# A change to a kernel

A Trainium2 kernel in raw Bass. Each change is traced through the code before it is run; then its result is given, and at the end why.

## The inputs

From the reference program:

~~~python
D_MODEL = 1024
BATCH = 1
SEQ = 256
DEPTH = 2
CHUNK = 64
D_HEAD = 64
QBLOCK = 128
ROPE_THETA = 10000.0
EPS = 1e-6
A_HEADS = 4
A_DV = 2 * D_HEAD
B_HEADS = 8
B_LOOKBACK = 8
B_BAND = (B_LOOKBACK + 1) * CHUNK
B_MAX_REL = 256
B_REL_SIZE = CHUNK + B_MAX_REL
C_HEADS = 4
C_DV = 2 * D_HEAD
N_BRANCH = 3
D_FF = 2816
A_QK = A_HEADS * 2 * D_HEAD
A_V = A_HEADS * A_DV
B_QKV = B_HEADS * D_HEAD
C_QK = C_HEADS * D_HEAD
C_V = C_HEADS * C_DV
SPLITS = (A_QK, A_QK, A_V, B_QKV, B_QKV, B_QKV, C_QK, C_QK, C_V, C_V, N_BRANCH * D_MODEL)
IN_COLS = sum(SPLITS)
DEPTH_2 = 1
GRID_W = 64
CTX_LEN = 256
D_MIX = D_MODEL
F_WIDTH = D_MIX // 4
N_FGROUPS = 4
FGROUP_DIM = F_WIDTH // N_FGROUPS
SSD_WIDTH = D_MIX - F_WIDTH
SSD_HEAD_DIM = 64
SSD_HEADS = SSD_WIDTH // SSD_HEAD_DIM
SSD_GROUPS = 4
HEADS_PER_GROUP = SSD_HEADS // SSD_GROUPS
D_STATE = 128
BC_WIDTH = SSD_GROUPS * D_STATE
CONV_DIM = SSD_WIDTH + 2 * BC_WIDTH
D_CONV = 7
CHUNK_2 = 128
XBC_OFF = F_WIDTH + SSD_WIDTH
def setup_inputs(seed=0):
    out = dict(first_inputs(seed))
    for name, value in second_inputs(seed + 1).items():
        if name != "x":
            out[name + "_2"] = value
    return out
def setup_inputs(seed=0):
    import zlib
    import numpy as np
    out = dict(_drawn_inputs(seed))
    spreads = {}
    factors = {'ffn1_norm': 3.332,
     'a_q_norm': 4.504,
     'a_k_norm': 4.52,
     'a_lambda_q1': 4.159,
     'a_subln': 4.328,
     'b_q_norm': 8.0,
     'b_k_norm': 8.0,
     'c_out_norm': 16.975,
     'ffn2_norm': 4.953,
     'b_ada_2': 13.679,
     'g_post_mix_2': 23.712,
     'g_post_ffn_2': 23.832,
     'conv_b_2': 46.529,
     'd_skip_2': 46.222,
     'g_ssd_2': 23.336,
     'a_lambda_q2': 3.685,
     'b_rel_bias': 3.731,
     'ctx_2': 8.0,
     'c_ctx_2': 7.156,
     'g_pre_mix_2': 7.481,
     'g_pre_ffn_2': 6.224,
     'a_log_2': 3.793}
    for name, (base, spread) in spreads.items():
        noise = np.random.default_rng([zlib.crc32(name.encode()), seed]).standard_normal(out[name].shape)
        drawn = base * np.exp(spread * noise) if base else spread * noise
        out[name] = __import__('jax').numpy.asarray(drawn.astype(out[name].dtype))
    for name, factor in factors.items():
        out[name] = (out[name] * factor).astype(out[name].dtype)
    return out
~~~

## The kernel

This version passes the check below. Parts that the changes do not touch are left out, as marked.

~~~python
import math
from contextlib import ExitStack
import numpy as np
import concourse.bass as bass
from concourse import mybir
F32 = mybir.dt.float32
F32R = mybir.dt.float32r
ALU = mybir.AluOpType
ACT = mybir.ActivationFunctionType
AX = mybir.AxisListType
P = 128
D = 1024
KT = D // P
S = 256
ST = S // P
DEPTH = 2
# ... lines 17 to 21 left out
BLK = 16
SLAB = BLK * P
PART = SLAB // 2
# ... lines 25 to 32 left out
LAYER_SLABS = FFN20 + FFN_SLABS
WIN20 = 0
WIN2_SLABS = 12
WOUT20 = WIN20 + WIN2_SLABS
# ... lines 37 to 39 left out
NS = 5
BLOCK2_0 = DEPTH * LAYER_SLABS
# ... lines 42 to 46 left out
FFN_AT = (0, FFN20, LAYER_SLABS, LAYER_SLABS + FFN20, BLOCK2_0 + FFN30)
# ... lines 48 to 51 left out
ORDER = (("dt", 0), ("conv", 0), ("uz", 0), ("uz", 1), ("conv", 1), ("conv", 2), ("conv", 3), ("conv", 4), ("conv", 5),
         ("conv", 6), ("conv", 7), ("conv", 8), ("uz", 2), ("conv", 9), ("conv", 10), ("conv", 11), ("uz", 3), ("conv", 12),
         ("conv", 13), ("uz", 4), ("uz", 5), ("uz", 6), ("uz", 7))
# ... lines 55 to 60 stand in the diff
    after = {}
    for f in range(len(FFN_AT)):
        for i in range(1, FI):
            if ada_of(f, i) is not None:
                after[FFN_AT[f] + 3 * i - 1] = (True, ada_of(f, i))
            if ctx_of(f, i) is not None:
                after[FFN_AT[f] + 3 * i - 1] = (False, CTX0 + ctx_of(f, i))
# ... lines 68 to 73 left out
STREAM = weight_stream()
PLACE = {g: i for i, (is_ada, g) in enumerate(STREAM) if not is_ada}
ADA_PLACE = {a: i for i, (is_ada, a) in enumerate(STREAM) if is_ada}
SPLITS = {g: sum(1 for h in PLACE if PLACE[h] <= PLACE[g] and PLACE[h] % NS == PLACE[g] % NS) for g in PLACE}
# ... lines 78 to 84 left out
        self.eng, self.sem, self.n = eng, sem, 0
    def done(self, ins):
        self.n += 1
        ins.then_inc(self.sem, 1)
        self.eng.wait_ge(self.sem, self.n)
# ... lines 90 to 104 left out
TAPS = 7
# ... lines 106 to 109 left out
NCONV = 14
# ... lines 111 to 115 left out
def build_program(nc, t):
# ... lines 117 to 120 left out
    def sb(name, shape, dtype=F32):
        size = 4 * int(np.prod(shape[1:]))
        base[0] += (size + 31) // 32 * 32
        return at(name, shape, dtype, base[0] - (size + 31) // 32 * 32)
# ... lines 125 to 129 left out
    raw = sb("raw", [P, NS, SLAB])
    wlo = at("wlo", [P, NS, SLAB], F32R, ring0)
    whi = sb("whi", [P, NS, SLAB], F32R)
    xT = sb("xT", [P, KT, S])
    gains_all = sb("gains_all", [P, 3 * DEPTH * KT])
    hhi0 = operand_base()
    hhi = sb("hhi", [P, KT, S], F32R)
    hlo = sb("hlo", [P, KT, S], F32R)
    ident = sb("ident", [P, P])
    ones = sb("ones", [P, P])
    mods_raw = sb("mods_raw", [P, 2 * N_ADA, 2])
# ... lines 141 to 152 left out
    rscale = sb("rscale", [P, RB])
    g0 = operand_base()
    gate_sig = sb("gate_sig", [P, 3 * KT, S])
# ... lines 156 to 160 left out
    qkA = sb("qkA", [P, ST, 2, 512])
# ... lines 162 to 165 left out
    qkB = sb("qkB", [P, ST, 2, 512])
    y_b = at("y_b", [P, ST, 512], F32, b0)
    c0 = base[0]
    qkC = sb("qkC", [P, ST, 2, 256])
    t0 = base[0]
    tmp = sb("tmp", [P, 2, 1024])
# ... lines 172 to 175 left out
    hid_hi, hid_lo = ([at(f"hid_{part}{b}", [P, 2, S], F32R, at_b + 2048 * j) for b, at_b in enumerate((c0, base[0]))]
                      for j, part in enumerate(("hi", "lo")))
    qkT = sb("qkT", [P, 8, S])
    sqB = at("sqB", [P, 2, 1024], F32, base[0])
    pT = sb("pT", [P, 16, P])
# ... lines 181 to 185 left out
    h1hi = sb("h1hi", [P, KT, S], F32R)
    h1lo = sb("h1lo", [P, KT, S], F32R)
# ... lines 188 to 190 left out
    pv = sb("pv", [P, PVN])
    rope_cos = sb("rope_cos", [P, ST, HD])
    rope_sin = sb("rope_sin", [P, ST, HD])
    cosg = sb("cosg", [P, ST, 2, HD])
    sing = sb("sing", [P, ST, 2, HD])
    decay = sb("decay", [P, CH, S])
    small = sb("small", [P, 256])
    assert base[0] <= 229344, base[0]
    e0 = base[0]
    ctxT = sb("ctxT", [P, KT, S])
# ... lines 201 to 206 stand in the diff
                              for j, name in enumerate(("cvar", "crsq", "cstep", "crs")))
    spare = [g0]
    def over(name, shape, dtype=F32):
# ... lines 210 to 228 left out
    cpre = at("cpre", [P, 2, 512], F32, a0)
# ... lines 230 to 257 left out
    dtT = at("dtT", [P, S], F32, p0 + 8128)
# ... lines 259 to 275 left out
    ps = ctx.enter_context(nc.psum_tensor("ps", [P, 8, 512], F32))
    ps_flat = ps[:, :, :].rearrange("p b n -> p (b n)")
    def sem(name):
        return ctx.enter_context(nc.semaphore(name))
    landed = [sem(f"slab_landed{s}") for s in range(NS)]
    hi_done = [sem(f"slab_hi_done{s}") for s in range(NS)]
    lo_done = [sem(f"slab_lo_done{s}") for s in range(NS)]
    used = [sem(f"slab_used{s}") for s in range(NS)]
# ... lines 284 to 297 left out
        sem(n) for n in ("gate_scaled", "gate_evac", "sig_ready", "hid_ready", "hid_hi_ready", "hid_lo_ready"))
# ... lines 299 to 319 left out
        sem(n) for n in ("csq_ready", "csum_done", "cvar_ready", "crsq_ready", "crs_ready", "cnorm_ready", "cmod_ready"))
    hc_hi_ready, hc_lo_ready = sem("hc_hi_ready"), sem("hc_lo_ready")
    cpre_evac, cconv_low, cconv_sig, cconv_silu = (sem(n) for n in ("cpre_evac", "cconv_low", "cconv_sig", "cconv_silu"))
    ctok_done, ctok_ready = sem("ctok_done"), sem("ctok_ready")
# ... lines 324 to 329 stand in the diff
    dtT_ready, dt_tok_done = sem("dtT_ready"), sem("dt_tok_done")
    base_ready, conv_ready, conv_low, conv_sig, conv_silu = (
        sem(n) for n in ("base_ready", "conv_ready", "conv_low", "conv_sig", "conv_silu"))
# ... lines 333 to 340 left out
        sem(n) for n in ("cb_done", "seg_ready", "yoff_done", "yoff_ready", "y_done"))
# ... lines 342 to 348 left out
    def slab_used(eng, g):
        eng.wait_ge(used[PLACE[g] % NS], PLACE[g] // NS + 1)
    def ada_used(eng, count):
        for slot in range(NS):
            at_least(eng, used[slot], max([ADA_PLACE[a] // NS + 1 for a in range(count) if ADA_PLACE[a] % NS == slot] + [0]))
    def wait_chunk(eng, c):
        if c % 2 == 0 and c < 22:
            eng.wait_ge(proj2_done, c // 2 + 1)
        else:
            slab_used(eng, BLOCK2_0 + WIN20 + c // 2)
    def out_tile(k):
        return ps[:, 4 + k // 2, k % 2 * S:(k % 2 + 1) * S] if k < KT - 1 else ps[:, 0, 0:S]
# ... lines 361 to 364 left out
    def _(sp):
# ... lines 366 to 368 left out
        def load_part(g, c, signal):
            sp.dma_start(raw[:, g, c * PART:(c + 1) * PART], t["w"][g][:, c * PART:(c + 1) * PART]).then_inc(signal, 16)
# ... lines 371 to 379 left out
        def load(g):
            while loaded[0] <= PLACE[g]:
                i = loaded[0]
                slot, n = i % NS, i // NS
                if n > 0:
                    sp.wait_ge(used[slot], n)
                sp.dma_start(raw[:, slot, :], t["w"][i]).then_inc(landed[slot], 16)
                loaded[0] += 1
        for l in range(DEPTH):
            first = l * LAYER_SLABS
            for pos in range(LAYER_SLABS):
# ... lines 391 to 393 left out
                if l == 0 and pos == PROJ0 - 8:
                    for dst, src in ((ident, "ident"), (rope_cos, "rope_cos"), (rope_sin, "rope_sin"), (decay, "decay")):
# ... lines 396 to 402 left out
                if l == 0 and pos == FFN20 + 8:
                    for dst, src in ((ctxT, "ctx"), (pc, "pc")):
# ... lines 405 to 410 left out
        for pos in range(BLOCK2_SLABS):
            load(BLOCK2_0 + pos)
# ... lines 413 to 418 left out
    @block.gpsimd
    def _(pool):
        step = Steps(pool, pool_step)
# ... lines 422 to 428 stand in the diff
            form = "p (h d) -> p h d"
            return pool.tensor_tensor(out.rearrange(form, d=64), x.rearrange(form, d=64),
                                      w.unsqueeze(2).to_broadcast([P, NH, 64]), ALU.mult)
        for n in range(NF3):
# ... lines 433 to 436 left out
            if n == 2:
                pool.wait_ge(block2_landed, 16 * 2)
                for k in range(4):
                    v = ctxT[:, 2 * k:2 * k + 2, :]
# ... lines 441 to 445 left out
            if n == 3:
                pool.wait_ge(crs_ready, 1)
                for k in range(KT):
                    ins = pool.tensor_tensor(ctxT[:, k, :], ctxT[:, k, :], crs[:, :], ALU.mult)
                ins.then_inc(cnorm_ready, 1)
        for j in range(4):
            pool.wait_ge(hc_hi_ready, j + 1)
            c = slice(2 * j, 2 * j + 2)
            pool.tensor_tensor(hlo[:, c, :], ctxT[:, c, :], hhi[:, c, :].bitcast(F32), ALU.subtract).then_inc(hc_lo_ready, 1)
        cut_lo(CTX0)
        cut_lo(CTX0 + 1)
        for j in range(N_CTX):
            if j + 2 < N_CTX:
                cut_lo(CTX0 + j + 2)
            pool.wait_ge(cconv_sig, j + 1)
            for h in range(2):
                c = 2 * j + h
                if 1 <= c <= 10:
                    cols = slice(h * S, (h + 1) * S)
# ... lines 465 to 473 left out
        b2 = BLOCK2_0
        cut_lo(b2 + 2)
        pool.wait_ge(hx_lo_ready, 4)
        cut_lo(b2 + 3)
        cut_lo(b2 + 4)
# ... lines 479 to 482 left out
        for p in range(5, 10):
# ... lines 484 to 487 left out
            cut_lo(b2 + p)
        silu(10)
        cut_lo(b2 + 10)
# ... lines 491 to 503 left out
        for tt in range(ST):
# ... lines 505 to 507 left out
        for j in range(3):
            if j == 2:
                cut_lo(b2 + WOUT20 + 2)
# ... lines 511 to 513 left out
        cut_lo(b2 + WOUT20 + 3)
        cut_lo(b2 + FFN30)
# ... lines 516 to 523 left out
    def _(act):
        step = Steps(act, act_step)
        def cut_hi(g):
            if N_SLABS <= g < CTX0:
# ... lines 528 to 534 stand in the diff
                ins = act.activation(h1hi[:, k, :], xT[:, k, :], ACT.Identity, scale=gains_all[:, k:k + 1])
            ins.then_inc(h_hi_ready, 1)
        def first_part(g):
            act.wait_ge(part_landed[g], 16)
            act.activation(whi[:, g, 0:PART], raw[:, g, 0:PART], ACT.Copy).then_inc(part_hi, 1)
        def second_part(g):
            act.wait_ge(landed[g], 16)
            act.activation(whi[:, g, PART:SLAB], raw[:, g, PART:SLAB], ACT.Copy).then_inc(hi_done[g], 1)
# ... lines 543 to 563 left out
        def ffn(g0, f):
# ... lines 565 to 567 left out
            def hidden_hi(i):
# ... lines 569 to 571 left out
                act.activation(hid_hi[i % 2][:, :, :], t_hid[:, :], ACT.Copy).then_inc(hid_hi_ready, 1)
            def ctx_half(j):
                return slice(S if j == 0 else 0, S if j == N_CTX - 1 else 2 * S)
            def ctx_conv(i):
                bank = 6 - 2 * (i % 2)
                if ctx_of(f, i + 1) is not None:
                    cut_hi(CTX0 + ctx_of(f, i + 1))
                j = ctx_of(f, i)
                if j is not None:
                    cols = slice(0, S if j == N_CTX - 1 else 2 * S)
                    slab_used(act, CTX0 + j)
# ... lines 583 to 585 left out
                    act.activation(cpre[:, j % 2, cols], ps[:, bank, cols], ACT.Copy).then_inc(cpre_evac, 1)
# ... lines 587 to 592 left out
                if 0 <= i - 4 < N_CTX:
# ... lines 594 to 596 left out
                if i == 8:
                    act.wait_ge(csums_done, 1)
                    act.activation(tail_c, ps[:, bank, 0:48], ACT.Exp).then_inc(tail_ready, 1)
            def ctx_tokens(i):
                bank = 6 - 2 * (i % 2)
                j = i - 5
                if not 0 <= j < N_CTX:
                    return
                act.wait_ge(ctok_done, j + 1)
                for h in range(2):
                    c = 2 * j + h
                    if 1 <= c <= 10:
                        q = c - 1 if c <= XC else c - 1 - XC
                        dst = (cxs_tok if c <= XC else cb_tok)[:, :, q * P:(q + 1) * P]
                        ins = act.activation(dst, ps[:, bank, h * S:(h + 1) * S].rearrange("p (t n) -> p t n", n=P), ACT.Copy)
# ... lines 612 to 645 left out
        for l in range(DEPTH):
# ... lines 647 to 681 left out
            def evacuate(stage, dst, banks, first=2048):
                act.wait_ge(att_full, l * NATT + stage + 1)
                act.activation(dst, ps_flat[:, first:first + banks], ACT.Copy).then_inc(att_free, 1)
# ... lines 685 to 762 left out
            act.activation(yT_hi[:, 0:8, :], ps_flat[:, 2048:4096], ACT.Copy).then_inc(yT_hi_ready, 1)
# ... lines 764 to 771 left out
            act.activation(yT_hi[:, 8:12, :], ps_flat[:, 2048:3072], ACT.Copy).then_inc(yT_hi_ready, 1)
            cut_hi(m + 36)
            cut_hi(m + 37)
            for half in range(2):
                act.wait_ge(m_ready, 2 * l + half + 1)
                act.activation(m_hi[:, 4 * half:4 * half + 4, :], merged[:, 4 * half:4 * half + 4, :],
                               ACT.Copy).then_inc(m_hi_ready, 1)
# ... lines 779 to 788 left out
            if l == DEPTH - 1:
                act.wait_ge(cmod_ready, 1)
                slab_used(act, m - 1)
                for j in range(4):
                    c = slice(2 * j, 2 * j + 2)
                    act.activation(hhi[:, c, :], ctxT[:, c, :], ACT.Copy).then_inc(hc_hi_ready, 1)
            token_rsqrt(n + 2, S)
            ffn(m, 2 * l + 1)
        b2 = BLOCK2_0
# ... lines 798 to 801 left out
        cut_hi(b2 + 2)
# ... lines 803 to 805 left out
        cut_hi(b2 + 3)
        rsqrt2(0)
        cut_hi(b2 + 4)
        for j in range(4):
            for c in range(2):
                k = 2 * j + c
                act.wait_ge(gx_ready, k + 1)
                act.activation(hhi[:, k, :], gx[:, j % 2, c * S:(c + 1) * S], ACT.Identity,
                               bias=mods[:, k, 0:1]).then_inc(hx_hi_ready, 1)
        act.wait_ge(states_done, 1)
        for d in range(2):
            src = ps[:, 4 + 2 * d:6 + 2 * d, :].rearrange("p b (g n) -> p (b g) n", n=S)[:, :, 0:192]
            ins = act.activation(hstate[:, d, 0, :].rearrange("p (g n) -> p g n", n=192), src, ACT.Copy)
# ... lines 819 to 833 left out
        def tokens(q):
            act.wait_ge(tok_done, q + 1)
            dst = xs_tok[:, :, 2 * q * P:(2 * q + 2) * P] if q < 3 else b_tok[:, :, 2 * (q - 3) * P:(2 * q - 4) * P]
            act.activation(dst.rearrange("p t (c n) -> p c t n", n=P), ps[:, 6, :].rearrange("p (c t n) -> p c t n", t=ST, n=P),
                           ACT.Copy).then_inc(tok_ready, 1)
# ... lines 839 to 845 left out
        for c, (kind, j) in enumerate(ORDER):
            if c == 9:
                act.wait_ge(sums_done, 1)
# ... lines 849 to 855 stand in the diff
                    act.wait_ge(dft_done, 1)
                    act.activation(w1[:, :, :], ps_flat[:, 2048:3072], ACT.Copy).then_inc(dft_evac, 1)
                if c in (8, 10, 12, 15, 17):
# ... lines 859 to 867 left out
            else:
                wait_chunk(act, c)
                dst = u_t[:, j, :] if j < 2 else z_t[:, j - 2, :]
                act.activation(dst, ps[:, c % 4, 0:S], ACT.Copy).then_inc(uz_evac, 1)
                if c == 12:
                    tokens(2)
            if c == 7:
                act.wait_ge(dft_done, 2)
                act.activation(u_t[:, :, :], ps[:, 6, :], ACT.Copy).then_inc(dft_evac, 1)
            if c % 2 == 1 and 1 <= c // 2:
                cut_hi(b2 + c // 2 + 4)
# ... lines 879 to 881 left out
        cut_hi(b2 + WOUT20 + 3)
        z_sigmoid(1)
        z_sigmoid(2)
        slab_used(act, b2 + WOUT20 - 1)
        act.activation(hhi[:, 0:2, :], u_t[:, :, :], ACT.Copy).then_inc(ycat_hi_ready, 1)
# ... lines 887 to 890 left out
        for j in range(1, 4):
            act.wait_ge(y_normed, j)
            act.activation(hhi[:, 2 * j:2 * j + 2, :], z_t[:, 2 * j - 2:2 * j, :], ACT.Copy).then_inc(ycat_hi_ready, 1)
        cut_hi(b2 + FFN30)
# ... lines 895 to 898 left out
        for j in range(3):
            slab_used(act, b2 + WOUT20 + j)
# ... lines 901 to 905 left out
            if j == 0:
                cut_hi(b2 + FFN30 + 1)
# ... lines 908 to 911 left out
        slab_used(act, b2 + WOUT20 + 3)
# ... lines 913 to 916 left out
        cut_hi(b2 + FFN30 + 2)
        rsqrt2(3)
        for k in range(KT):
            act.wait_ge(gx_ready, KT + k + 1)
            act.activation(hhi[:, k, :], gx[:, k // 2 % 2, k % 2 * S:(k % 2 + 1) * S], ACT.Identity,
                           bias=mods[:, 3 * KT + k, 0:1]).then_inc(hx_hi_ready, 1)
        cut_hi(b2 + FFN30 + 3)
        ffn(b2 + FFN30, 2 * DEPTH)
        for j in range(4):
            if j < 3:
                act.wait_ge(acc_done, 3 * 2 * DEPTH + j + 1)
            else:
                slab_used(act, b2 + FFN30 + FFN_SLABS - 1)
# ... lines 930 to 935 left out
    def _(pe):
        def weights(g):
            slot = PLACE[g] % NS
            pe.wait_ge(lo_done[slot], SPLITS[g])
            return slot
        def settle(bank):
            cols = ones[:, :].rearrange("p (m s n) -> p m s n", m=2, s=2)
            for q in range(4):
                ins = pe.matmul(ps[32 * q:32 * q + 32, bank, 256:320].rearrange("p (m n) -> p m n", m=2), ones[:, 0:32],
                                cols[:, :, q % 2, :], start=True, stop=True, tile_position=(0, 32 * q))
            return ins
        LE, GE, GT, LT = (tri[:, j, :] for j in range(4))
        dAc, dAx = ([dA[v][:, 24 * i:24 * i + 24] for i in range(2)] for v in range(2))
        def block3(out, slot, b, hi, lo, start, stop, skip=False):
            w_hi, w_lo = (w[:, slot, b * P:(b + 1) * P] for w in (whi, wlo))
# ... lines 951 to 956 stand in the diff
                pe.wait_ge(first_landed, 16)
            pe.wait_ge(sq_added, n + 1)
            ins = pe.matmul(ps[:, bank, 0:S], ones[:, :], sq[:, 0, :], start=True, stop=True)
            if token_major:
                for tt in range(ST):
                    ins = pe.matmul(ps[:, bank, S + tt:S + tt + 1], sq[:, 0, tt * P:(tt + 1) * P], ones[:, 0:1],
                                    start=True, stop=True)
            ins.then_inc(ssum_done, 1)
        def ffn(g0, f, n, h_hi, h_lo):
            def chunk(g, bank):
                slot = weights(g)
                for c in range(2):
                    for k in range(KT):
                        ins = block3(ps[:, bank, c * S:(c + 1) * S], slot, c * KT + k, h_hi[:, k, :],
# ... lines 971 to 982 left out
            def ctx_first(i):
                bank = 6 - 2 * (i % 2)
                j = ctx_of(f, i)
                if j is not None:
# ... lines 987 to 993 stand in the diff
                    ins.then_inc(used[slot], 1)
                if i == 8:
                    pe.wait_ge(dA_ready, 1)
                    pe.wait_ge(block2_landed, 16 * 5)
                    f_, b_ = slice(0, 12), slice(12, 24)
                    sums = (((GT, dAc[0][:, f_]), (ones[:, :], dAc[1][:, f_])), ((LT, dAc[0][:, b_]),),
                            ((GT, dAc[1][:, f_]),), ((LT, dAc[1][:, b_]), (ones[:, :], dAc[0][:, b_])))
                    for q, terms in enumerate(sums):
                        for t_, (lhs, rhs) in enumerate(terms):
                            ins = pe.matmul(ps[:, bank, 12 * q:12 * q + 12], lhs, rhs, start=(t_ == 0), stop=(t_ == len(terms) - 1))
                    ins.then_inc(csums_done, 1)
            def ctx_second(i):
# ... lines 1006 to 1014 stand in the diff
                    pe.wait_ge(cpre_evac, min(i - 1, N_CTX))
                    if i == 8:
                        pe.wait_ge(tail_ready, 1)
                    pe.wait_ge(cconv_silu, j + 1)
                    for h in range(2):
                        c = 2 * j + h
                        if 1 <= c <= 10:
                            src = cxs_t[:, c - 1, :] if c <= XC else cb_t[:, c - 1 - XC, :]
                            for tt in range(ST):
                                ins = pe.transpose(ps[:, bank, h * S + tt * P:h * S + (tt + 1) * P],
                                                   src[:, tt * P:(tt + 1) * P], ident[:, :])
                    ins.then_inc(ctok_done, 1)
            def ctx_evacuated(i):
                if ctx_of(f, i) is not None:
# ... lines 1029 to 1031 left out
                if 5 <= i < 5 + N_CTX:
# ... lines 1033 to 1047 left out
            for j in range(4 if f > 0 else 0):
                pe.wait_ge(h_lo_ready, 4 * n + j + 1)
                for half in range(2):
                    slot = weights(g0 + half) if j == 0 else PLACE[g0 + half] % NS
# ... lines 1052 to 1092 left out
        for l in range(DEPTH):
# ... lines 1094 to 1096 left out
            def group(g):
                if g >= 2:
                    pe.wait_ge(proj_evac, NGRP * l + g - 1)
                for half in range(2):
                    slot = weights(m + PROJ0 + 2 * g + half)
                    for kk in range(4):
# ... lines 1103 to 1105 left out
                        w_hi, w_lo = (w[:, slot, kk * 512:(kk + 1) * 512] for w in (whi, wlo))
# ... lines 1107 to 1117 left out
            def transposes(k, tiles, first=2048):
                for j, tile in enumerate(tiles):
                    ins = pe.transpose(ps_flat[:, first + j * P:first + (j + 1) * P], tile, ident[:, :])
                ins.then_inc(att_full, 1)
            def scores(k, width):
                tt = 1 if width == S else 0
                for j in range(4):
                    for par in range(2):
                        rows = slice(64 * par, 64 * par + 64)
# ... lines 1127 to 1130 left out
            def gate_half(k, c):
                bank, slot = (k + 2) % 4, PLACE[m + GATE0 + k] % NS
# ... lines 1133 to 1135 left out
                for kk in range(KT):
                    ins = block3(ps[:, bank, c * S:(c + 1) * S], slot, c * KT + kk, h1hi[:, kk, :],
# ... lines 1138 to 1140 left out
            def gate_slab(k, settled=False):
                bank = (k + 2) % 4
# ... lines 1143 to 1147 left out
                if settled:
                    settle(bank)
                for c in range(2):
                    for kk in range(KT):
                        ins = block3(ps[:, bank, c * S:(c + 1) * S], slot, c * KT + kk, h1hi[:, kk, :],
                                     h1lo[:, kk, :], start=(kk == 0), stop=(kk == KT - 1))
                ins.then_inc(used[slot], 1)
            def q_and_k(qk, heads_per_tile_cols):
                return [qk[:, tt, part, c * P:(c + 1) * P] for part in range(2)
                        for c in range(heads_per_tile_cols) for tt in range(ST)]
            def values(h):
                cols = slice(h * P, (h + 1) * P)
# ... lines 1160 to 1162 left out
            def b_head(p):
                h = 2 * (p % 4) + p // 4
                return slice(h * HD, (h + 1) * HD)
# ... lines 1166 to 1224 left out
            for j in range(2):
                for par in range(2):
                    rows = slice(64 * par, 64 * par + 64)
# ... lines 1228 to 1235 left out
            for h in range(CH):
                cols = slice(h * P, (h + 1) * P)
# ... lines 1238 to 1270 left out
            def wout(q, half):
                slot = weights(m + WOUT0 + q) if half == 0 else PLACE[m + WOUT0 + q] % NS
# ... lines 1273 to 1288 left out
        def sums2(k, count, bank, src, waits):
            for j in range(count):
                if j % 2 == 0:
                    pe.wait_ge(sq2_ready, waits[j // 2])
                ins = pe.matmul(ps[:, bank, 0:S], ones[:, :], src[:, j, :], start=(j == 0), stop=(j == count - 1))
            ins.then_inc(sum2_done, 1)
        b2 = BLOCK2_0
        pe.wait_ge(x_ready, 4 * NF3 - 3)
        sums2(0, KT, 0, sq[:, :, :], [1, 2, 3, 4])
        def state(d, g, bank, pairs):
            for j, (lhs, rhs) in enumerate(pairs):
                ins = pe.matmul(ps[:, bank + 2 * d + g // 2, (g % 2) * S:(g % 2) * S + 192], lhs[:, g * P:(g + 1) * P],
# ... lines 1301 to 1303 left out
        pe.wait_ge(ctok_ready, N_CTX)
        pe.wait_ge(xw_ready, 1)
        for d in range(2):
            for g in range(NG):
                ins = state(d, g, 4, [(cb_tok[:, i, :], xw_c[i][:, d, :]) for i in range(2)])
        ins.then_inc(states_done, 1)
        def projected(c, ins):
            if c % 2 == 0 and c < 22:
                ins.then_inc(proj2_done, 1)
            else:
                ins.then_inc(used[PLACE[b2 + c // 2] % NS], 1)
        for j in range(4):
            pe.wait_ge(hx_lo_ready, j + 1)
# ... lines 1317 to 1329 stand in the diff
            pe.wait_ge({"dt": dtT_ready, "conv": conv_ready, "uz": uz_evac}[before], j + 1)
            for k in range(KT):
                ins = block3(ps[:, c % 4, 0:S], slot, (c % 2) * KT + k, hhi[:, k, :], hlo[:, k, :],
                             start=(k == 0), stop=(k == KT - 1))
            projected(c, ins)
# ... lines 1335 to 1346 left out
        def tokens(q):
# ... lines 1348 to 1351 left out
            for c in range(2):
                j = 2 * q + c
                src = xs_t[:, j, :] if j < XC else b_t[:, j - XC, :]
                for tt in range(ST):
                    ins = pe.transpose(ps[:, 6, (2 * c + tt) * P:(2 * c + tt + 1) * P], src[:, tt * P:(tt + 1) * P], ident[:, :])
            ins.then_inc(tok_done, 1)
        for c in range(4, 23):
            projection(c)
# ... lines 1360 to 1366 stand in the diff
                f_, b_ = slice(0, 12), slice(12, 24)
                sums = ((GT, dAx[0][:, f_]), (LT, dAx[1][:, b_]), (ones[:, :], dAx[0][:, f_]), (ones[:, :], dAx[1][:, b_]),
                        (LE, dAx[0][:, f_]), (GE, dAx[0][:, b_]), (LE, dAx[1][:, f_]), (GE, dAx[1][:, b_]))
# ... lines 1370 to 1386 left out
            if c == 7:
                pe.wait_ge(dft_evac, 1)
                for ch in range(2):
                    for tt in range(ST):
                        for part in range(2):
                            ins = pe.matmul(ps[:, 6, ch * S:(ch + 1) * S],
                                            w1[:, tt, ch * S + part * P:ch * S + (part + 1) * P], dft_tok[:, tt, part, :],
                                            start=(tt == 0 and part == 0), stop=(tt == 1 and part == 1))
# ... lines 1395 to 1405 left out
        for tt in range(ST):
            for g in range(NG):
                tok = slice(tt * P, (tt + 1) * P)
# ... lines 1409 to 1417 left out
        def turned(e):
            tt = e // 2
            pe.wait_ge(yoff_ready, e + 1)
            for m in range(XC):
                pe.matmul(ps_flat[:, m * S + tt * P:m * S + (tt + 1) * P], yoff[:, e % 2, m * P:(m + 1) * P], ident[:, :],
# ... lines 1423 to 1445 left out
        def wout(q, first, last):
            slot = weights(b2 + WOUT20 + q) if first == 0 else PLACE[b2 + WOUT20 + q] % NS
            for c in range(2):
                for k in range(first, last):
                    if q == 0 and c == 0 and k % 2 == 0:
                        pe.wait_ge(ycat_lo_ready, k // 2 + 1)
                    ins = block3(out_tile(2 * q + c), slot, c * KT + k, hhi[:, k, :], hlo[:, k, :],
# ... lines 1453 to 1465 left out
        for v, (bank, src) in enumerate(three):
            pe.wait_ge(out_folded, v + 1)
            for k in (0, 1, 6, 7) if v == 0 else (0, 1, 4, 5, 6, 7):
                if k >= 4:
                    pe.wait_ge((sq2_ready, out_gsq, xg_ready)[v], (7 if v == 0 else 0) + k + 1)
                ins = pe.matmul(ps[:, bank, 0:S], ones[:, :], src[:, k, :], start=(k == 0), stop=(k == 7))
            ins.then_inc(sum2_done, 1)
        ffn(BLOCK2_0 + FFN30, 2 * DEPTH, NF3, hhi, hlo)
# ... lines 1474 to 1481 left out
    def _(dve):
        step = Steps(dve, dve_step)
        done = step.done
        def tt_(out, a, b, op):
            return dve.tensor_tensor(out, a, b, op)
# ... lines 1487 to 1489 left out
            return dve.scalar_tensor_tensor(out, s, 1.5, r0, ALU.add, ALU.mult)
        def cut_lo(g):
            if N_SLABS <= g < CTX0:
# ... lines 1493 to 1499 stand in the diff
            dve.tensor_scalar(var[:, 0:width], ps[:, bank, 0:width], 1.0 / D, EPS, ALU.mult, ALU.add)\
               .then_inc(var_ready, 1)
            dve.wait_ge(rsq_ready, n + 1)
# ... lines 1503 to 1510 left out
        def ada(n):
            slot, a = ADA_PLACE[n] % NS, ADA_COLS[n]
            dve.wait_ge(landed[slot], 16 * (ADA_PLACE[n] // NS + 1))
            for b in range(2):
                for v in (1, 0) if a < ADA_CTX else (0,):
                    block = raw[:, slot, b * D:(b + 1) * D]
                    ins = dve.scalar_tensor_tensor(c_product[:, b, :] if v else block, block, 1.0, c_rows[:, v, :], ALU.mult, ALU.mult, accum_out=mods_raw[:, 2 * a + b, v:v + 1])
            ins.then_inc(used[slot], 1)
        def low(n, j):
            dve.wait_ge(h_hi_ready, 4 * n + j + 1)
            for k in (2 * j, 2 * j + 1):
                ins = dve.scalar_tensor_tensor(h1lo[:, k, :], xT[:, k, :], gains_all[:, n * KT + k:n * KT + k + 1],
                                               h1hi[:, k, :].bitcast(F32), ALU.mult, ALU.subtract)
# ... lines 1524 to 1546 left out
        def modulation(first, last, count, width):
            m = slice(first, last)
# ... lines 1549 to 1573 left out
        def ctx_conv(j, h):
            c = 2 * j + h
            if 1 <= c <= 10:
                q = c - 1
                cols = slice(h * S, (h + 1) * S)
                dve.wait_ge(cpre_evac, j + 1)
                at_least(dve, cconv_silu, j - 1)
                src, dst = cpre[:, j % 2, cols], cpost[:, j % 2, cols]
# ... lines 1582 to 1589 left out
        def ffn(g0, f):
            r2b = rscale[:, 0:S].unsqueeze(1).to_broadcast([P, 2, S])
            pair = "p (a b) -> p a b"
            def gate(i):
                bank = 4 + 2 * (i % 2)
                slab_used(dve, g0 + 3 * i - 1 if i else g0)
                tt_(t_gate[:, :].rearrange(pair, a=2), ps[:, bank, :].rearrange(pair, a=2), r2b, ALU.mult)\
# ... lines 1597 to 1600 left out
            def up(i):
                bank = 5 + 2 * (i % 2)
# ... lines 1603 to 1605 left out
                tt_(t_hid[:, :], ps[:, bank, :], t_up[:, :], ALU.mult).then_inc(hid_ready, 1)
            def hidden_lo(i):
                dve.wait_ge(hid_hi_ready, f * FI + i + 1)
                tt_(hid_lo[i % 2][:, :, :].rearrange("p a b -> p (a b)"), t_hid[:, :],
                    hid_hi[i % 2][:, :, :].rearrange("p a b -> p (a b)").bitcast(F32),
                    ALU.subtract).then_inc(hid_lo_ready, 1)
# ... lines 1612 to 1615 left out
            for i in range(1, FI):
                gate(i)
                cut_lo(g0 + 3 * i + 2)
                if f == 3 and 0 <= i - 3 < N_CTX:
# ... lines 1620 to 1630 left out
                if f == 3 and 0 <= i - 3 < N_CTX:
# ... lines 1632 to 1637 left out
                if ada_of(f, i + 1) is not None:
                    ada(ada_of(f, i + 1))
                if f == 2 and i == 2:
                    modulation(0, 2 * KT, 2 * ADA_CTX, 2)
                    done(dve.tensor_scalar(amix[:, :, :], mods[:, KT:2 * KT, :], 1.0, None, ALU.add))
# ... lines 1643 to 1648 stand in the diff
                        ins = dve.tensor_scalar(ctxT[:, k, :], ctxT[:, k, :], amix[:, k, 1:2], mods[:, k, 1:2], ALU.mult, ALU.add)
                    ins.then_inc(cmod_ready, 1)
                if f == 3 and i == 4:
# ... lines 1652 to 1657 left out
                if f == 3 and i == 9:
                    dve.wait_ge(block2_landed, 16 * 5)
                    dve.tensor_copy(ident_r[:, :], ident[:, :])
# ... lines 1661 to 1666 left out
        def first_part(g):
            dve.wait_ge(part_hi, g + 1)
            c = slice(0, PART)
            tt_(wlo[:, g, c], raw[:, g, c], whi[:, g, c].bitcast(F32), ALU.subtract).then_inc(part_lo, 1)
        def second_part(g):
            dve.wait_ge(hi_done[g], 1)
            c = slice(PART, SLAB)
            tt_(wlo[:, g, c], raw[:, g, c], whi[:, g, c].bitcast(F32), ALU.subtract).then_inc(lo_done[g], 1)
# ... lines 1675 to 1681 left out
        for l in range(DEPTH):
# ... lines 1683 to 1710 left out
            for part in range(2):
                d = slice(part * HD, (part + 1) * HD)
                tt_(cosg[:, :, part, :], rope_cos[:, :, :], vec("a_qk")[:, d].unsqueeze(1).to_broadcast([P, ST, HD]), ALU.mult)
                ins = tt_(sing[:, :, part, :], rope_sin[:, :, :],
# ... lines 1715 to 1718 left out
            done(tt_(lam, small[:, 226:227], small[:, 227:228], ALU.subtract))
# ... lines 1720 to 1734 left out
            def rope(qk, tt, heads, cos, sin):
                parts = 2
                n_ = parts * heads * HD
                x4 = qk[:, tt, :, :].rearrange("p c (h d) -> p c h d", d=HD)
                a4, b4 = (tmp[:, j, 0:n_].rearrange("p (c h d) -> p c h d", c=parts, d=HD) for j in range(2))
                for part in range(parts):
                    bc = lambda tab, d0: tab(part)[:, d0:d0 + 32].unsqueeze(1).to_broadcast([P, heads, 32])
                    full = cos(part).unsqueeze(1).to_broadcast([P, heads, HD])
                    tt_(a4[:, part], x4[:, part], full, ALU.mult)
                    tt_(b4[:, part, :, 0:32], x4[:, part, :, 32:64], bc(sin, 0), ALU.mult)
                    ins = tt_(b4[:, part, :, 32:64], x4[:, part, :, 0:32], bc(sin, 32), ALU.mult)
# ... lines 1746 to 1767 left out
            def score_max(k, stage, score, keys, bias):
                dve.wait_ge(att_full, l * NATT + stage + 1)
                src = ps_flat[:, 2048:2048 + 8 * keys].rearrange("p (m n) -> p m n", m=8)
                if bias is None:
# ... lines 1772 to 1801 left out
            for score, r in both:
                for h in range(AH):
                    ins = dve.scalar_tensor_tensor(score[:, h, :], score[:, h, :], small[:, r + h:r + h + 1],
                                                   score[:, 4 + h, :], ALU.mult, ALU.subtract)
# ... lines 1806 to 1878 left out
            def transposed_lo(j, a, b):
                dve.wait_ge(yT_hi_ready, 2 * l + j + 1)
                tt_(yT_lo[:, a:b, :].rearrange("p a b -> p (a b)"), ps_flat[:, 2048:2048 + (b - a) * S],
                    yT_hi[:, a:b, :].rearrange("p a b -> p (a b)").bitcast(F32), ALU.subtract)\
# ... lines 1883 to 1890 left out
            for q in range(6):
                branch, half = q // 2, q % 2
                slab_used(dve, m + BR0 - PROJ0 + q)
                part = ps_flat[:, (1 - half) * 1024:(2 - half) * 1024]
                g = gate_sig[:, branch * KT + 4 * half:branch * KT + 4 * half + 4, :].rearrange("p a b -> p (a b)")
                mg = merged[:, 4 * half:4 * half + 4, :].rearrange("p a b -> p (a b)")
                if branch == 0:
                    tt_(mg, part, g, ALU.mult).then_inc(br_evac, 1)
                else:
                    tt_(g, part, g, ALU.mult).then_inc(br_evac, 1)
# ... lines 1901 to 1910 left out
                if q >= 4:
                    dve.wait_ge(m_hi_ready, 2 * l + half + 1)
                    c = slice(4 * half, 4 * half + 4)
                    tt_(m_lo[:, c, :], merged[:, c, :], m_hi[:, c, :].bitcast(F32), ALU.subtract)\
# ... lines 1915 to 1937 left out
        b2 = BLOCK2_0
        update = add_ffn(DEPTH * LAYER_SLABS - FFN_SLABS, 2 * DEPTH - 1)
        for j in range(4):
            update(j)
        def norm2_start(k, bank, channels):
            v = x_var if k == 0 else var2[:, :]
            dve.wait_ge(sum2_done, SUMS2[k])
            dve.tensor_scalar(v, ps[:, bank, 0:S], 1.0 / channels, EPS, ALU.mult, ALU.add).then_inc(var2_ready, 1)
# ... lines 1946 to 1948 left out
        def norm2(k, bank, channels):
            norm2_start(k, bank, channels)
# ... lines 1951 to 1956 left out
        def hx_low(j, first, count, signal):
            for c in range(2):
                k = 2 * j + c
                dve.wait_ge(hx_hi_ready, count + k + 1)
                ins = dve.scalar_tensor_tensor(hlo[:, k, :], gx[:, j % 2, c * S:(c + 1) * S], mods[:, first + k, 0:1],
                                               hhi[:, k, :].bitcast(F32), ALU.add, ALU.subtract)
# ... lines 1963 to 1990 left out
        for j in range(NCONV):
# ... lines 1992 to 2009 left out
            if j == 7:
                dve.wait_ge(tail_ready, 2)
                for d in range(2):
                    c = slice(12 * d, 12 * d + 12)
# ... lines 2014 to 2017 left out
        cut_lo(b2 + 11)
# ... lines 2019 to 2025 left out
        cut_lo(b2 + WOUT20)
# ... lines 2027 to 2039 left out
        for e in range(4):
            carried_scale(e)
            within_weights(e)
            if e == 0:
                z_clamp(1)
                cut_lo(b2 + WOUT20 + 1)
            if e == 1:
                z_clamp(2)
        def ycat_low(j, src):
            dve.wait_ge(ycat_hi_ready, j + 1)
            tt_(hlo[:, 2 * j:2 * j + 2, :], src, hhi[:, 2 * j:2 * j + 2, :].bitcast(F32), ALU.subtract).then_inc(ycat_lo_ready, 1)
# ... lines 2051 to 2078 left out
        cut_lo(BLOCK2_0 + FFN30 + 1)
# ... lines 2080 to 2112 left out
        cut_lo(BLOCK2_0 + FFN30 + 2)
        cut_lo(BLOCK2_0 + FFN30 + 3)
        ffn(BLOCK2_0 + FFN30, 2 * DEPTH)
# ... lines 2116 to 2132 left out
def slab_blocks(w, chunks_first=True):
# ... lines 2134 to 2136 left out
    return b.transpose(order).reshape(P, k * m // BLK, SLAB).transpose(1, 0, 2)
# ... lines 2138 to 2145 left out
def wide_slabs(w):
    return list(w.reshape(2, 4, P, 512).transpose(0, 2, 1, 3).reshape(2, P, SLAB))
# ... lines 2148 to 2162 left out
def block2_stream(a):
    w = a["w_in_2"][0]
    parts = {("conv", j): w[:, 1024 + j * P:1024 + (j + 1) * P] for j in range(NCONV)}
# ... lines 2166 to 2175 left out
def lay_out(a):
# ... lines 2177 to 2220 left out
    parts = dict(conv_w=a["conv_w_2"][0].reshape(NCONV, P, TAPS).transpose(1, 0, 2).reshape(P, -1),
# ... lines 2222 to 2224 left out
        parts[name] = cols_on_partitions(a[name + "_2"][0])
# ... lines 2226 to 2242 left out
~~~

## The check

Each version is built for the chip and then run in the instruction-level simulator with its race detector on. The run must end, and the outputs must be finite and agree with the reference within bounds. A version can fail by a data race, a semaphore race, a deadlock, NaN or inf, wrong values, a read of memory that it has not written, or a refusal by the build. The simulator fills memory that was never written with NaN and refuses most reads of bytes that still belong to an earlier tile.

## Change 1, to the kernel above

~~~diff
--- before.py
+++ after.py
@@ -55,6 +55,7 @@
 CHUNK_OF = {what: c for c, what in enumerate(ORDER)}
 N_CTX = 6
 CTX0 = N_SLABS + 2
+DT_SLABS = (BLOCK2_0 + WIN20, CTX0)
 def ctx_of(f, i):
     return i - 2 if f == 3 and 2 <= i <= N_CTX + 1 else None
 def weight_stream():
@@ -201,6 +202,7 @@
     pc = sb("pc", [P, PCN])
     mods = sb("mods", [P, 6 * KT, 2])
     amix = sb("amix", [P, KT, 2])
+    sel = sb("sel", [P, 32])
     assert base[0] <= 229344, base[0]
     csq = at("csq", [P, KT, S], F32, a0 + 4096)
     cvar, crsq, cstep, crs = (at(name, [P, S], F32, a0 + 12288 + 1024 * j)
@@ -324,6 +326,7 @@
     cdt_done, csums_done, h0_ready = (
         sem(n) for n in ("cdt_done", "csums_done", "h0_ready"))
     dt_low, dt_act, a_exp, dA_ready = (sem(n) for n in ("dt_low", "dt_act", "a_exp", "dA_ready"))
+    sel_ready = sem("sel_ready")
     sq2_ready, sum2_done, var2_ready, rsq2_ready = (sem(n) for n in ("sq2_ready", "sum2_done", "var2_ready", "rsq2_ready"))
     hx_hi_ready, hx_lo_ready = sem("hx_hi_ready"), sem("hx_lo_ready")
     proj2_done = sem("proj2_done")
@@ -422,7 +425,7 @@
         def cut_lo(g):
             slot = PLACE[g] % NS
             pool.wait_ge(hi_done[slot], SPLITS[g])
-            for c in (slice(0, SLAB // 2), slice(SLAB // 2, SLAB)):
+            for c in (slice(0, SLAB // 2), slice(SLAB // 2, SLAB))[1 if g in DT_SLABS else 0:]:
                 ins = pool.tensor_tensor(wlo[:, slot, c], raw[:, slot, c], whi[:, slot, c].bitcast(F32), ALU.subtract)
             ins.then_inc(lo_done[slot], 1)
         def per_head(out, x, w):
@@ -528,7 +531,8 @@
                 return
             slot = PLACE[g] % NS
             act.wait_ge(landed[slot], 16 * (PLACE[g] // NS + 1))
-            act.activation(whi[:, slot, :], raw[:, slot, :], ACT.Copy).then_inc(hi_done[slot], 1)
+            c = slice(PART if g in DT_SLABS else 0, SLAB)
+            act.activation(whi[:, slot, c], raw[:, slot, c], ACT.Copy).then_inc(hi_done[slot], 1)
         def first_hi(j):
             act.wait_ge(x_landed[j], 16)
             for k in (2 * j, 2 * j + 1):
@@ -849,7 +853,7 @@
                 act.activation(tail_x, ps[:, 7, 128:224], ACT.Exp).then_inc(tail_ready, 1)
             if kind == "dt":
                 wait_chunk(act, c)
-                act.activation(dtT[0:24, :], ps[0:24, c % 4, 0:S], ACT.Copy).then_inc(dtT_ready, 1)
+                act.activation(dtT[:, :], ps[:, c % 4, 0:S], ACT.Copy).then_inc(dtT_ready, 1)
             elif kind == "conv":
                 conv_base(j)
                 if c == 5:
@@ -951,6 +955,14 @@
             pe.matmul(out, w_hi, hi, start=start, stop=False, skip_group_check=skip)
             pe.matmul(out, w_lo, hi, start=False, stop=False, skip_group_check=skip)
             return pe.matmul(out, w_hi, lo, start=False, stop=stop, skip_group_check=skip)
+        def strips(bank, slot, parts):
+            for part in parts:
+                for k in range(KT):
+                    q = k % 4
+                    ins = pe.matmul(ps[32 * q:32 * q + 32, bank, 0:S], raw[:, slot, k * P:k * P + 32], part[:, k, :],
+                                    start=(k < 4 and part is parts[0]), stop=(k >= 4 and part is parts[-1]),
+                                    tile_position=(0, 32 * q))
+            return ins
         def token_sums(n, token_major):
             bank = 6 if token_major else 7
             if n == 0:
@@ -987,7 +999,9 @@
                     if j == 0:
                         pe.wait_ge(hc_lo_ready, 4)
                     slot = weights(CTX0 + j)
-                    for c in range(1 if j == N_CTX - 1 else 2):
+                    if j == 0:
+                        strips(bank, slot, (ctxT,))
+                    for c in range(1 if j == 0 else 0, 1 if j == N_CTX - 1 else 2):
                         for k in range(KT):
                             ins = block3(ps[:, bank, c * S:(c + 1) * S], slot, c * KT + k, hhi[:, k, :], hlo[:, k, :],
                                          start=(k == 0), stop=(k == KT - 1))
@@ -1006,9 +1020,10 @@
                 bank = 6 - 2 * (i % 2)
                 if i == 3:
                     pe.wait_ge(cpre_evac, 2)
+                    pe.wait_ge(sel_ready, 1)
                     for tt in range(ST):
-                        ins = pe.transpose(ps[:, bank, 24 * tt:24 * tt + 24], cpre[0:24, 0, tt * P:(tt + 1) * P],
-                                           ident[0:24, 0:24])
+                        ins = pe.matmul(ps[:, bank, 24 * tt:24 * tt + 24], cpre[:, 0, tt * P:(tt + 1) * P], sel[:, 0:24],
+                                        start=True, stop=True)
                     settle(bank).then_inc(cdt_done, 1)
                 j = i - 5
                 if 0 <= j < N_CTX:
@@ -1317,13 +1332,14 @@
             if j == 0:
                 pe.wait_ge(var2_ready, 1)
                 pe.wait_ge(x_ready, 4 * NF3)
-            for c in range(4):
+            for c in range(1, 4):
                 slot = weights(b2 + c // 2) if j == 0 else PLACE[b2 + c // 2] % NS
                 for k in (2 * j, 2 * j + 1):
                     ins = block3(ps[:, c, 0:S], slot, (c % 2) * KT + k, hhi[:, k, :], hlo[:, k, :],
                                  start=(k == 0), stop=(k == KT - 1))
                 if j == 3:
                     projected(c, ins)
+        projected(0, strips(0, PLACE[b2] % NS, (hhi[:, :, :].bitcast(F32), hlo[:, :, :].bitcast(F32))))
         def projection(c):
             slot = weights(b2 + c // 2)
             before, j = ORDER[c - 4]
@@ -1360,7 +1376,8 @@
             if c == 4:
                 pe.wait_ge(h0_ready, 1)
                 for tt in range(ST):
-                    ins = pe.transpose(ps[:, 7, 24 * tt:24 * tt + 24], dtT[0:24, tt * P:(tt + 1) * P], ident[0:24, 0:24])
+                    ins = pe.matmul(ps[:, 7, 24 * tt:24 * tt + 24], dtT[:, tt * P:(tt + 1) * P], sel[:, 0:24],
+                                    start=True, stop=True)
                 ins.then_inc(dt_tok_done, 1)
             if c == 8:
                 pe.wait_ge(dA_ready, 2)
@@ -1493,7 +1510,8 @@
                 return
             slot = PLACE[g] % NS
             dve.wait_ge(hi_done[slot], SPLITS[g])
-            tt_(wlo[:, slot, :], raw[:, slot, :], whi[:, slot, :].bitcast(F32), ALU.subtract).then_inc(lo_done[slot], 1)
+            c = slice(PART if g in DT_SLABS else 0, SLAB)
+            tt_(wlo[:, slot, c], raw[:, slot, c], whi[:, slot, c].bitcast(F32), ALU.subtract).then_inc(lo_done[slot], 1)
         def token_scale(n, width):
             bank = 6 if width == RB else 7
             dve.wait_ge(ssum_done, n + 1)
@@ -1643,6 +1661,10 @@
                     done(tt_(amix[:, :, :], amix[:, :, :], vec2("g_pre_mix").unsqueeze(2).to_broadcast([P, KT, 2]), ALU.mult))
                     dve.wait_ge(crsq_ready, 1)
                     newton(cvar[:, :], crsq[:, :], cstep[:, :], crs[:, :]).then_inc(crs_ready, 1)
+                if f == 2 and i == 3:
+                    done(tt_(sel[:, :], ident[:, 0:32], ident[:, 32:64], ALU.add))
+                    done(tt_(sel[:, :], sel[:, :], ident[:, 64:96], ALU.add))
+                    tt_(sel[:, :], sel[:, :], ident[:, 96:128], ALU.add).then_inc(sel_ready, 1)
                 if f == 2 and i == 4:
                     dve.wait_ge(cnorm_ready, 1)
                     for k in range(KT):
~~~

### Trace

**Step 1. Hunks in order.**
- Constant `DT_SLABS = (BLOCK2_0 + WIN20, CTX0)`: the two slabs whose chunk 0 is the dt chunk.
- New buffer `sel` [P, 32] F32, 128 bytes per partition.
- New semaphore `sel_ready`.
- Pool `cut_lo`: skips columns 0..1023 for `DT_SLABS`.
- ACT `cut_hi`: does only `slice(PART, SLAB)` for `DT_SLABS`.
- ACT evacuation of dt: all 128 partitions of `ps[:, c % 4, 0:S]` into `dtT`.
- PE `strips`: fp32 matmuls from `raw` into four 32-partition strips of one bank.
- PE `ctx_first`: chunk 0 of slab CTX0 goes through `strips`.
- PE `ctx_second`, i == 3: transpose replaced by a matmul with `sel`; new wait.
- PE block-2 start: the `c` loop begins at 1; `projected(0, strips(...))` comes after the `j` loop.
- PE c == 4: transpose replaced by a matmul with `sel`.
- DVE `cut_lo`: second half only for `DT_SLABS`.
- DVE f == 2, i == 3: builds `sel`.

**Step 2. Cuts.** Who still reads the first half of `whi` and `wlo` in these slabs? PART = 2048 // 2 = 1024 and KT·P = 1024, so chunk 0 is exactly columns 0..1023. `ctx_first` now starts `block3` at c = 1 for j = 0, and the block-2 loop starts at c = 1, so for these slabs `block3` addresses only blocks 8..15, columns 1024..2047. The slice `[1:]` leaves one iteration in the Pool version, so `ins` is defined. Each cutter still increments its semaphore once. No reader is left without a writer. `wlo` is placed by `at(..., ring0)`; the line defining `ring0` is left out, but even if it shares bytes with `raw`, the first half is no longer overwritten, which is what `strips` needs.

**Step 3. `strips` arithmetic and legality.** For k = 0, q = 0, output is partitions 0..31, weights `raw[:, slot, 0:32]`, start True. For k = 3, q = 3, partitions 96..127, start True. For k = 4, q = 0, start False. For k = 7, stop True on the last part. Each quadrant gets one start, and the Trainium skill's PSUM page says the written bits are cleared per bank and quadrant, so four open groups in different quadrants do not disturb each other. Output start partitions 0, 32, 64, 96 match the column tile positions. Operands are all F32: `raw`, `ctxT`, and `hhi`/`hlo` bitcast. With two parts, the first part starts and the second part's k ≥ 4 stops, giving raw·(hhi + hlo). Sound.

**Step 4. `sel`.** The three adds give `sel[p, j]` = 1 where p mod 32 = j. A matmul of `cpre[:, 0, 128 tokens]` against `sel[:, 0:24]` has shape [128, 24] and adds the four strips per token, so the result equals the old transpose. The first two adds go through `done`, which waits; the last increments `sel_ready`. PE waits `sel_ready` >= 1 in f = 3, i = 3; the c == 4 use is later on the same queue, so that wait covers it too. The DVE write is in f = 2 and waits on no f = 3 work, so no cycle appears. The DVE wait for the `ident` load is not in the printed lines. The sum of bytes cannot be formed; the growth is 128.

**Step 5. `ctx_first`.** PE takes `slot = weights(CTX0 + j)`, waiting on `lo_done`, which follows `hi_done`, which follows `landed`, so `raw` has landed. `strips(bank, slot, (ctxT,))` comes first, then c = 1 `block3`, then `ins.then_inc(used[slot], 1)`. The slot is released after both chunks, and matmuls complete in program order. `ctxT` was read in full by the low cut before `hc_lo_ready` 4, so its final values precede the strips. This place closes with the release after the last read.

**Step 6. Block-2 start: is the slot still held when `strips` reads it?** The loop body at j = 3 runs c = 1, 2, 3. At c = 1, `projected(1, ins)` takes the else arm: `ins.then_inc(used[PLACE[b2 + 0] % NS], 1)`. That is the single release of slab b2. Next come c = 2 and c = 3, and only after the loop `strips(0, PLACE[b2] % NS, ...)` reads `raw[:, slot, k*P:k*P + 32]` for k = 0..7, twice.

The reader of the release is SP: `if n > 0: sp.wait_ge(used[slot], n)` and then `sp.dma_start(raw[:, slot, :], t["w"][i])`. For i = PLACE[b2] + 5, the slot is the same and n = PLACE[b2] // 5 + 1. Slabs occupying that slot up to and including b2 number exactly n, so c = 1's increment satisfies the wait. Is SP held by something earlier? Loads PLACE[b2]+1 to +4 wait for slabs PLACE[b2]-4 to -1, which precede b2 in the stream. Their releases do not depend on `strips`. Nothing printed orders the DMA after the sixteen matmuls, so the DMA write and the PE reads of `raw` are unordered.

**Step 7. The other semaphore of the same hunk.** `projected` for even c increments `proj2_done`. In program order at j = 3, `projected(2)` now comes first, bringing it to 1, and `projected(0)` comes after, bringing it to 2. ACT at c = 0 does `wait_chunk(act, 0)`: `eng.wait_ge(proj2_done, 0 // 2 + 1)`, which is 1. So it passes when chunk 2's last matmul completes. ACT then runs `act.activation(dtT[:, :], ps[:, 0, 0:S], ACT.Copy)` while PE still has the c = 3 matmuls and then `strips` writing bank 0.

Could ACT be delayed otherwise? The c == 0 branch's own wait is this one, and the earlier ACT waits on hidden lines would have to name the strips' completion; the only signal `strips` raises is the second `proj2_done`. ACT's c = 0 evacuation precedes its c = 2 `proj2_done` >= 2 wait in the order of its loop. So the read of bank 0 has no order against the sixteen writes to it, the same bank and all four quadrants, and bank 0 may still hold the sums from `sums2(0, KT, 0, ...)`. The skill's PSUM page treats two engines on one bank and quadrant at once as a collision.

The same engine makes both increments in a fixed order, so the wait is met by a definite increment; it is merely the wrong one. This is a missing order between accesses, not an ambiguous wait.

**Step 8. Remaining places.** At c == 4 the `sel` matmul reads all of `dtT`; its rows 24..127 are written by the widened copy, so no unwritten bytes arise there. `projection(4)` waits `dtT_ready` before writing bank 0 again, which holds as before. The matmuls into bank 7 each start and stop alone in disjoint columns.

**Step 9. Weighing.** The cuts, the strips, `sel` and the context half hold. The block-2 hunk moves chunk 0 behind chunks 1 and 2 without moving the signals: `used` is raised before the last read of `raw`, and `proj2_done` reaches 1 before bank 0 is written. Both are unordered accesses on any schedule. Wrong values would be the consequence, but the race detector is expected to meet the unordered bank 0 access or the DMA overwrite first. The forecast is a data race.

Verdict before the run: it fails with a data race (chance of passing: 3 in 100).

### Result

The version failed with a data race.

~~~text
RaceCondition: Single-core race (core 0)
WRITE(raw_49) without proper synchronization with prior op READ(raw_49) which is PE instruction #10116, but this WRITE is only synchronized with PE instructions through #10103. The current op is SDMA packets on HWDGE queue of SP (qSPDynamicHW) engines 0,1,2,3,4,5,6,7,8,9,10,11,12,13,14,15 (#270 on engine 0).
Prior Instruction I-13613 :  PE Matmult out=[dt.float32@ps_set:[[4096, 32], [1, 256]]] in=[dt.float32@hhi_54_set:[[2048, 128], [1, 256]], dt.float32@raw_49_set+4096:[[10240, 128], [1, 32]]] start_tensor_calc=True stop_tensor_calc=False tile_size=(128, 32) tile_position=(0, 0) 
Current Instruction I-688 :  SP DMACopy wait:S[slab_used2]>=49 out=[dt.float32@raw_49_set+4096:[[10240, 128], [1, 2048]]] in=[dt.float32@in_w_dram_set+64749568:[[2048, 128], [1, 2048]]] queue=qSPDynamicHW mode=Copy oob_is_err=True cce_op=AluOpType.bypass single_packet=False ant_dge_precooked=True  update:S[slab_landed2]+=16
~~~

## Why change 1 failed

Another version passed the same check. Against the failing version:

~~~diff
--- before.py
+++ after.py
@@ -355,6 +355,7 @@
         for slot in range(NS):
             at_least(eng, used[slot], max([ADA_PLACE[a] // NS + 1 for a in range(count) if ADA_PLACE[a] % NS == slot] + [0]))
     def wait_chunk(eng, c):
+        c = 1 - c if c < 2 else c
         if c % 2 == 0 and c < 22:
             eng.wait_ge(proj2_done, c // 2 + 1)
         else:
@@ -1323,6 +1324,7 @@
                 ins = state(d, g, 4, [(cb_tok[:, i, :], xw_c[i][:, d, :]) for i in range(2)])
         ins.then_inc(states_done, 1)
         def projected(c, ins):
+            c = 1 - c if c < 2 else c
             if c % 2 == 0 and c < 22:
                 ins.then_inc(proj2_done, 1)
             else:
~~~

The release of slab b2 comes before its last reader. In the block-2 start, `for c in range(1, 4)` reaches `projected(c, ins)` at c = 1 when j == 3. There the else arm increments `used[PLACE[b2] % NS]`. Twelve matmuls follow for c = 2 and 3, then `strips(0, PLACE[b2] % NS, ...)` reads columns of the same `raw` slot.

The message fits. `#10103` is c = 1's last matmul, and 10103 + 12 + 1 = 10116 is the first strip (block 0, `hhi` k = 0). Slot 2 with `S[slab_used2]>=49` makes PLACE[b2] = 48·5 + 2 = 242. The DMA source offset 64749568 / 262144 = 247 is the slab five places on. `sp.wait_ge(used[slot], n)` is therefore satisfied too early. This rule comes from the code and the message.

Both added `c = 1 - c if c < 2 else c` lines cure it. In `projected`, chunk 1 now raises `proj2_done` and the strips raise `used`; in `wait_chunk`, the waits swap to match.

A chip would be harmed too (not run): the increment marks only c = 1's matmul, so the DMA can overwrite weights still to be read.

The trace in hindsight. The cause reached is the reported one. Step 6 decided it: the release at c = 1, the sixteen strip reads after it, and n = PLACE[b2] // 5 + 1, here 242 // 5 + 1 = 49 as in the message. Step 7's second fault, ACT reading bank 0 on the first `proj2_done` before the strips write it, is not in the message; the passing version lacks it, since chunk 0 now waits on `used`, raised by the last strip. Step 9 left open which of the two is met first; the DMA overwrite was. The pass settles, for the simulator only, step 4's doubt about the `ident` load. Steps 2 and 4 touched left-out lines and said so.

To carry over. When a change moves one chunk's matmuls behind others that share its weight slot, check that the slot's release and the per-chunk done signal move to whichever instruction now reads or writes last.
